# A change to a kernel

A Trainium2 kernel in raw Bass for eight cores. Each change is traced through the code before it is run; then its result is given, and at the end why.

## The inputs

From the reference program:

~~~python
D_MODEL = 1024
BATCH = 4
SEQ = 4096
DEPTH = 4
DEC_BATCH = 8
DEC_SEQ = 32
PAST_LEN = 2048
CHUNK = 64
N_MIXERS = 4
EXPAND = 2
D_INNER = EXPAND * D_MODEL
MLP_BLOCK = 128
MLP_GROUPS = 8
MLP_GROUP_W = D_INNER // MLP_GROUPS
SCONV_W = 3
CCONV_W = 31
POOL_WINDOWS = (2, 4, 8, 16)
POOL_GROUPS = len(POOL_WINDOWS)
POOL_GROUP_W = D_INNER // POOL_GROUPS
POOL_HIST = max(POOL_WINDOWS) - 1
EPS = 1e-6
kernel_name = "hybrid_streaming_encoder_step"
def setup_inputs(seed: int = 0) -> dict:
    key = jax.random.key(seed)
    ks = jax.random.split(key, 32)
    f32 = jnp.float32
    D, E = D_MODEL, D_INNER
    def nrm(k, shape, scale=1.0):
        return jax.random.normal(k, shape, f32) * scale
    return {
        "x_prompt": nrm(ks[0], (BATCH, SEQ, D)),
        "x_sample": nrm(ks[1], (DEC_BATCH, DEC_SEQ, D)),
        "state_conv_b": nrm(ks[2], (DEC_BATCH, SCONV_W - 1, E)),
        "state_conv_c": nrm(ks[3], (DEC_BATCH, CCONV_W - 1, E), 0.5),
        "state_pool_d": nrm(ks[4], (DEC_BATCH, POOL_HIST, E)),
        "c_prompt": nrm(ks[5], (BATCH, D)),
        "c_sample": nrm(ks[6], (DEC_BATCH, D)),
        "w_ada": nrm(ks[7], (DEPTH, D, 3 * D), 0.5 * D ** -0.5),
        "b_ada": nrm(ks[8], (DEPTH, 3 * D), 0.02),
        "g_norm": 1.0 + nrm(ks[9], (DEPTH, D), 0.02),
        "w_in_a": nrm(ks[10], (D, 3 * E), D ** -0.5),
        "ln_a_g": 1.0 + nrm(ks[11], (E,), 0.02),
        "ln_a_b": nrm(ks[12], (E,), 0.02),
        "w_s_a": nrm(ks[13], (MLP_GROUPS, MLP_BLOCK, MLP_BLOCK), MLP_BLOCK ** -0.5),
        "b_s_a": 1.0 + nrm(ks[14], (MLP_GROUPS, MLP_BLOCK), 0.02),
        "w_out_a": nrm(ks[15], (E, D), E ** -0.5),
        "w_in_b": nrm(ks[16], (D, 4 * E), D ** -0.5),
        "w_conv_b": nrm(ks[17], (SCONV_W, E), SCONV_W ** -0.5),
        "w_out_b": nrm(ks[18], (E, D), E ** -0.5),
        "w_in_c": nrm(ks[19], (D, 3 * E), D ** -0.5),
        "w_conv_c": nrm(ks[20], (CCONV_W, E), CCONV_W ** -0.5),
        "b_conv_c": nrm(ks[21], (E,), 0.02),
        "ln_c_g": 1.0 + nrm(ks[22], (E,), 0.02),
        "ln_c_b": nrm(ks[23], (E,), 0.02),
        "w_out_c": nrm(ks[24], (E, D), E ** -0.5),
        "w_in_d": nrm(ks[25], (D, 2 * E), D ** -0.5),
        "w_pool_d": nrm(ks[26], (POOL_GROUPS, POOL_GROUP_W, POOL_GROUP_W), POOL_GROUP_W ** -0.5),
        "scale_pool_d": 1.0 + nrm(ks[27], (E,), 0.1),
        "w_out_d": nrm(ks[28], (E, D), E ** -0.5),
        "g_final": 1.0 + nrm(ks[29], (D,), 0.02),
    }
~~~

## The kernel

This version passes the check below. Parts that the changes do not touch are left out, as marked.

~~~python
import numpy as np
import concourse.bass as bass
import concourse.mybir as mybir
from concourse.bass_utils import run_bass_kernel_spmd
F32 = mybir.dt.float32
BF16 = mybir.dt.bfloat16
ALU = mybir.AluOpType
AF = mybir.ActivationFunctionType
AX = mybir.AxisListType.X
XY = mybir.AxisListType.XY
D = 1024
E = 2048
# ... lines 13 to 16 left out
NCOL = (HALO + NPA, NPA + 32)
# ... lines 18 to 22 left out
GW = 1120
# ... lines 24 to 40 left out
def v3(v, a):
    return v.rearrange("p (a b) -> p a b", a=a)
# ... lines 43 to 46 left out
        self.sem = nc.alloc_semaphore(name)
# ... lines 48 to 50 left out
    def tick(self, *key, by=1):
        self.n += by
        self.at[key] = self.n
        return by
    def __getitem__(self, key):
        return self.known.get(key if isinstance(key, tuple) else (key,), 1)
class Pair:
    def __init__(self, known):
        self.turn = 0
        self.slot = {}
# ... lines 61 to 63 left out
    def take(self, key):
        self.turn ^= 1
        self.slot[key] = self.turn
        before = self.held.get(self.turn)
        self.held[self.turn] = key
        return self.turn, before
    def of(self, key):
        return self.known["slot"].get(key, 0)
    def emptied(self, key, signals):
        name, value = self.known["out"].get(key, ("act", 1))
        return signals[name].sem, value
class Ring:
    def __init__(self, nc, known):
        self.sem = [nc.alloc_semaphore("ring_%d" % i) for i in range(NSLOT)]
# ... lines 78 to 83 left out
    def drop(self, spec, value):
        self.log.append(("drop", spec))
        self.left[spec] = value
    def layout(self):
        order = [s for what, s in self.log if what == "ask"]
        free, place, count, after, k = list(range(NSLOT)), {}, [0] * NSLOT, {}, 0
# ... lines 90 to 104 left out
    def slot(self, spec):
        return self.plan["place"].get(spec, (0, 16))[0]
# ... lines 107 to 112 left out
def build_program(known):
    nc = bass.Bass("TRN2", target_bir_lowering=False)
    def din(name, shape):
        return nc.dram_tensor(name, list(shape), F32, kind="ExternalInput").ap()
    def dout(name, shape):
        return nc.dram_tensor(name, list(shape), F32, kind="ExternalOutput").ap()
# ... lines 119 to 121 left out
    for l, nm, nt in ((0, "a", 24), (1, "b", 32), (2, "c", 24), (3, "d", 16)):
        w_dram["in%d" % l] = din("w_in_" + nm, [nt, 128, 2048])
    for l, nm in enumerate("abcd"):
        w_dram["out%d" % l] = din("w_out_" + nm, [8, 128, 2048])
    w_dram["pool"] = din("w_pool_d", [4, 128, 2048])
    w_dram["wT"] = din("w_pv_t", [8, 128, 2048])
    w_dram["wpv"] = nc.dram_tensor("w_fold", [8, 128, 2048], BF16).ap()
# ... lines 129 to 132 left out
    wrep_d = din("wrep", [128, 1024])
    ln_a_gb = din("ln_a_gb", [2, E])
    yp = dout("yp", [8, 128, 2048])
# ... lines 136 to 141 stand in the diff
        st_out[l] = (dout(nm + "_p", [128, 16 * HIST[l]]), dout(nm + "_s", [128, 16 * HIST[l]]))
    counts = known["counts"]
    pe = Signal(nc, "pe", counts)
# ... lines 145 to 148 left out
    ps = Pair(known["psum"])
    ring = Ring(nc, known["ring"])
    dma_sem = {}
    def landing(name):
        if name not in dma_sem:
            dma_sem[name] = nc.alloc_semaphore("in_" + name)
        return dma_sem[name]
# ... lines 156 to 183 left out
    sel = sb("sel", 128)
# ... lines 185 to 190 left out
    stat = sb("stat", 36)
# ... lines 192 to 198 left out
    neghalf = stat[:, 20:21]
    def tf(lo, n):
        assert lo + n <= TMPW
        return tmp[:, lo:lo + n]
# ... lines 203 to 205 left out
    PS = nc.alloc_psum_tensor("ps", [128, 4096], F32)[:, :]
    PSB = v3(PS, 8)
# ... lines 208 to 211 left out
    def ring_ap(spec):
        i = ring.slot(spec)
        return ringT[:, i * 2048:(i + 1) * 2048]
    def whole(g, sl, late=False):
        return PSB[:, 3 * sl:3 * sl + 3, 0:span(g, late)[1] // 3]
    def pieces(g, sl, late=False):
        W = span(g, late)[1] // 3
# ... lines 219 to 250 left out
    fx = stat[:, 0:16]
# ... lines 252 to 266 left out
    MEAN, RST, TT, FM, FV = 4544, 5632, (3456, 6720, 7808), 8896, 9280
    def geo2(g):
        NI = NCOL[g]
        NC = span(g, True)[1]
        WB = NC if g == 0 else NC + 30
        return NI, NC, NI - NC, NC // 2, WB // 2, WB // 2 + 12
# ... lines 273 to 295 left out
    def tensor(h):
# ... lines 297 to 301 left out
        def slot(key):
            sl, before = ps.take(key)
            if before is not None:
                h.wait_ge(*ps.emptied(before, signals))
            return sl
        def steps(sl, W, pairs_, first=True, last=True):
# ... lines 308 to 339 left out
        def norm_bc(g, l):
            W = norm_span(g, l)[2]
# ... lines 342 to 382 left out
        def phase0(g):
# ... lines 384 to 459 left out
            def sample_stats():
                h.wait_ge(dve.sem, dve["mix", 1, 2, 3])
                h.wait_ge(act.sem, act["ssq"])
                h.matmul(PSB[:, 7, 0:2], lhsT=qsum, rhs=stat[:, SO:SO + 2], start=True, stop=True).then_inc(pe.sem, pe.tick("sst"))
# ... lines 464 to 505 left out
        def phase1(g):
            for it in range(8):
# ... lines 508 to 512 left out
                for ci in range(2):
                    c = 2 * it + ci
                    for j, nm in enumerate(("cg", "hv", "z1", "bg")):
                        if c or j > 1:
                            w = weights(specs[j]) if ci == 0 else ring_ap(specs[j])
                            inproj((nm, g, c), g, v3(w, 8), ci)
                for sp, nm in zip(specs, ("cg", "hv", "z1", "bg")):
                    ring.drop(sp, pe.at[nm, g, 2 * it + 1])
                ada_hook(1, g, it)
        def fold(q, k):
# ... lines 523 to 529 left out
            sl = slot(("fold", q, k))
# ... lines 531 to 539 left out
                                       start=(cc == 0), stop=(cc == 3))
            ins.then_inc(pe.sem, pe.tick("fold", q, k))
            if k == 3:
                for sp in wspec + ospec:
# ... lines 544 to 550 stand in the diff
                R = v3(tb(RBUF[ci], 4480), 8)
                wd = conv_taps(ci).rearrange("p (j b m) -> p j b m", j=8, b=4)
                h.wait_ge(dve.sem, dve["wd", g, c])
                h.wait_ge(landing("shift_sp%d" % ci), 96 * (8 * g + c // 2 + 1))
# ... lines 555 to 557 left out
                        for j in range(4):
                            ins = h.matmul(PSB[32 * j:32 * j + 32, 3 * sl + bk_, at:at + n], lhsT=wd[:, 4 * hf + j, b, :],
                                           rhs=R[:, 4 * hf + j, 4 * b + m0:4 * b + m0 + n], start=(b == 0 and at == 0), stop=(b == 3), skip_group_check=True)
                ins.then_inc(pe.sem, pe.tick("cv", g, c))
# ... lines 562 to 568 stand in the diff
            def ztile(c):
                spec = ("in2", 16 + c // 2, g)
                w = v3(weights(spec) if c % 2 == 0 else ring_ap(spec), 8)
# ... lines 572 to 584 stand in the diff
                    ring.ask(sp)
                if i == 0:
                    inproj_pair(2, [("ag", g, 0), ("a", g, 0)], g, [(specs[1], 0), (specs[0], 0)])
                else:
                    for nm, sp in (("ag", specs[1]), ("a", specs[0])):
                        w = weights(sp) if i % 2 == 0 else ring_ap(sp)
                        inproj((nm, g, i), g, v3(w, 8), i % 2)
                if i % 2 == 1:
                    for sp, nm in zip(specs, ("a", "ag")):
                        ring.drop(sp, pe.at[nm, g, i])
# ... lines 595 to 609 left out
            sums(13)
            fold(qa, 3)
            sums(14)
# ... lines 613 to 622 stand in the diff
                    ztile(c + 4)
                    ada_hook(2, g, c + 4)
                    if c + 4 in (7, 9, 11):
                        fold(qb, (c - 1) // 2)
        def phase3(g):
            for j, c in enumerate(CORDER3):
# ... lines 629 to 633 left out
                else:
                    for nm, sp in (("pv", specs[0]), ("z3", specs[1])):
                        w = weights(sp) if j % 2 == 0 else ring_ap(sp)
                        inproj((nm, g, c), g, v3(w, 8), c % 2, late=True)
                if j % 2 == 1:
                    for sp, nm in zip(specs, ("pv", "z3")):
                        ring.drop(sp, pe.at[nm, g, c])
# ... lines 641 to 654 left out
        def out_phase(l, g):
            W = span(g, l > 1)[1] // 3
# ... lines 657 to 677 left out
            for d in range(8):
                if d >= 2:
                    w = v3(weights(specs[d]), 16)
                    sl = slot(("o", l, g, d))
# ... lines 682 to 686 left out
        def last_out():
# ... lines 688 to 721 left out
            def bc(q):
                h.wait_ge(act.sem, act["lroot", q])
                h.wait_ge(dve.sem, dve["lapp", q - 1, 7] if q else dve["var", 0, 4])
                h.matmul(PSB[:, 6, 0:WL], lhsT=sel, rhs=bd_l, start=True, stop=True).then_inc(pe.sem, pe.tick("lbc", q))
# ... lines 726 to 755 left out
    def scalar(h):
        def warm(fn, key):
            h.activation(out=stat[:, 22:23], in_=neghalf, func=fn).then_inc(act.sem, act.tick("warm", key))
# ... lines 759 to 761 left out
        def root(g, l):
            q96 = tf(QD, norm_span(g, l)[2])[0:96, :]
            h.wait_ge(dve.sem, dve["rec", g, l])
            h.activation(out=q96, in_=q96, func=AF.Sqrt).then_inc(act.sem, act.tick("root", g, l))
        def bc_out(g, l):
            _, n, W = norm_span(g, l)
            sl = ps.of(("nbc", g, l))
            h.wait_ge(pe.sem, pe["nbc", g, l])
            h.activation(out=v3(tf(RB, n), 3), in_=PSB[:, 3 * sl:3 * sl + 3, 0:W], func=AF.Copy).then_inc(act.sem, act.tick("bc", g, l))
            ps.out[("nbc", g, l)] = ("act", act.n)
        def ada_out(l, part, scr):
            h.wait_ge(pe.sem, pe["ada", l, part])
            h.activation(out=tf(scr, 256), in_=PSB[:, 6, 0:256], func=AF.Copy).then_inc(act.sem, act.tick("ada", l, part))
# ... lines 775 to 778 left out
        def phase0(g):
            for c in range(16):
                sl = ps.of(("u", g, c))
# ... lines 782 to 788 left out
            def front(bi):
                so = (bi % 2) * 10
                b0 = first_bank if bi == 0 else 0
                for hf in range(2):
# ... lines 793 to 800 left out
                    h.activation(out=gv, in_=PS[:, b0 * 512 + hf * 1024:b0 * 512 + (hf + 1) * 1024], func=AF.Gelu,
                                 accum_out=stat[:, so + hf:so + hf + 1]).then_inc(act.sem, act.tick("vg", g, bi, hf))
# ... lines 803 to 805 left out
                    h.activation(out=tb(JK, 1024), in_=gv, func=AF.Square,
                                 accum_out=stat[:, so + 2 + hf * 6:so + 3 + hf * 6]).then_inc(act.sem, act.tick("vsq", g, bi, hf))
                    if bi == nb - 1 and hf == 0:
                        scale_w(bi - 1)
            def scale_w(bi):
# ... lines 811 to 813 left out
                h.activation(out=wr, in_=W32, func=AF.Copy, scale=stat[:, (bi % 2) * 10 + 6:(bi % 2) * 10 + 7]).then_inc(act.sem, act.tick("wr", g, bi))
            def sample_front():
                h.wait_ge(pe.sem, pe["sv"])
                h.activation(out=gvs, in_=PSB[:, 2, :], func=AF.Gelu, accum_out=stat[:, SO:SO + 1]).then_inc(act.sem, act.tick("sg"))
                h.wait_ge(act.sem, act.n)
                h.activation(out=tb(JK, 512), in_=gvs, func=AF.Square, accum_out=stat[:, SO + 1:SO + 2]).then_inc(act.sem, act.tick("ssq"))
            def sample_scale():
                h.wait_ge(landing("wss"), 64)
                h.wait_ge(pool.sem, pool["rsS"])
                h.activation(out=wrs, in_=w32s, func=AF.Copy, scale=stat[:, SO + 6:SO + 7]).then_inc(act.sem, act.tick("wrs"))
# ... lines 824 to 833 left out
            for c in range(16):
                z, nz = zt0(g, c)
                sl = ps.of(("z0", g, c))
# ... lines 837 to 847 left out
        def phase1(g):
            NC = NCOL[g]
            for c in range(16):
                CG = cut1(c)[0]
                sl = ps.of(("cg", g, c))
# ... lines 853 to 855 left out
                h.activation(out=v3(tf(CG, NC), 3), in_=whole(g, sl), func=AF.Copy).then_inc(act.sem, act.tick("cg", g, c))
                ps.out[("cg", g, c)] = ("act", act.n)
                sl = ps.of(("z1", g, c))
                h.wait_ge(pe.sem, pe["z1", g, c])
                h.activation(out=v3(ysT[:, c, 0:NC], 3), in_=whole(g, sl), func=AF.Silu).then_inc(act.sem, act.tick("z1", g, c))
                ps.out[("z1", g, c)] = ("act", act.n)
                if c % 2:
# ... lines 863 to 869 stand in the diff
                    h.wait_ge(dve.sem, dve["glu" if g else "gl", g, c - 1])
                h.wait_ge(pe.sem, pe["ag", g, c])
                h.activation(out=v3(tf(SIG, NI), 3), in_=whole(g, sl), func=AF.Sigmoid).then_inc(act.sem, act.tick("sig", g, c))
                ps.out[("ag", g, c)] = ("act", act.n)
            def square2(c):
# ... lines 875 to 878 left out
                h.activation(out=tb(SQ, NC), in_=ysT[:, c, 0:NC], func=AF.Square).then_inc(act.sem, act.tick("sq2", g, c))
            def conv_out(c):
                ci = c % 2
                sl = ps.of(("cv", g, c))
# ... lines 883 to 892 left out
            def z_out(c):
                sl = ps.of(("z2", g, c))
                if c >= 6:
                    h.wait_ge(dve.sem, dve["ys", 2, g, c - 6])
# ... lines 897 to 907 stand in the diff
                h.activation(out=ysT[:, c, 0:NC].rearrange("p (m r) -> p r m", r=2), in_=v3(t, 2), func=AF.Silu,
                             scale=prmT[:, c, 4:5], bias=prmT[:, c, 5:6]).then_inc(act.sem, act.tick("n2", g, c))
            def fold_out(q, k):
                sl = ps.of(("fold", q, k))
                h.wait_ge(pe.sem, pe["fold", q, k])
                for hf in range(2):
                    o = v3(ring_ap(("fold", 2 * q + hf)), 8)[:, 2 * k:2 * k + 2, :]
                    h.activation(out=o, in_=PSB[:, 3 * sl:3 * sl + 2, 256 * hf:256 * hf + 256], func=AF.Copy).then_inc(act.sem, act.tick("fold", q, k, hf))
# ... lines 916 to 930 left out
            z_out(1)
            conv_out(15)
            square2(14)
# ... lines 934 to 945 stand in the diff
            for c in range(2, 16):
                if c + 4 < 16:
                    z_out(c + 4)
# ... lines 949 to 952 left out
        def phase3(g):
            NC = span(g, True)[1]
            wd = H3 + (NC if g == 0 else NC + H3)
            for j, c in enumerate(CORDER3):
# ... lines 957 to 961 left out
                if g == 1:
                    h.activation(out=pv[:, 0:H3], in_=outP[3][:, c, :], func=AF.Copy).then_inc(act.sem, act.tick("hist", c))
                    h.activation(out=pv[:, H3 + NPA:2 * H3 + NPA], in_=stT[:, c, HS[3]:HS[3] + H3], func=AF.Copy).then_inc(act.sem, act.tick("hist", c, 1))
                sl = ps.of(("pv", g, c))
                h.wait_ge(pe.sem, pe["pv", g, c])
                for src, cc, n, nb, smp in pieces(g, sl, True):
                    h.activation(out=shp(pv[:, H3 + cc + smp * H3:H3 + cc + smp * H3 + n], nb), in_=src, func=AF.Copy).then_inc(act.sem, act.tick("pv", g, c))
                ps.out[("pv", g, c)] = ("act", act.n)
                sl = ps.of(("z3", g, c))
                h.wait_ge(pe.sem, pe["z3", g, c])
                h.activation(out=v3(ysT[:, c, 0:NC], 3), in_=whole(g, sl, True), func=AF.Silu).then_inc(act.sem, act.tick("ys3z", g, c))
                ps.out[("z3", g, c)] = ("act", act.n)
                if j % 2:
                    ada_hook(3, g, j // 2)
                    if g == 1 and j // 2 in (2, 4):
                        p = j // 2 // 2 - 1
                        h.wait_ge(pe.sem, pe["rows", p])
                        h.activation(out=pooled[:, 256 * p:256 * p + 256], in_=PSB[:, 6 + p, 0:256], func=AF.Copy).then_inc(act.sem, act.tick("rows", p))
# ... lines 980 to 989 left out
        def last_out():
            for d in range(8):
                square(0, 4, d)
            for u in range(28):
# ... lines 994 to 999 left out
                if u >= 10 and (u - 10) % 8 == 0:
                    q = (u - 10) // 8
                    h.wait_ge(dve.sem, dve["lspread", q])
                    h.activation(out=bd_l, in_=bd_l, func=AF.Sqrt).then_inc(act.sem, act.tick("lroot", q))
# ... lines 1004 to 1017 left out
        h.activation(out=rs_f, in_=PS[:, 0:1024], func=AF.Copy, scale=32.0).then_inc(act.sem, act.tick("rsf"))
        h.activation(out=rss_f, in_=PSB[:, 2, 0:256], func=AF.Copy, scale=32.0).then_inc(act.sem, act.tick("rssf"))
# ... lines 1020 to 1030 left out
    def vector(h):
        def rec(g, l):
            W = norm_span(g, l)[2]
# ... lines 1034 to 1038 left out
        def scale(g, l, d):
            c0, n, _ = norm_span(g, l)
            h.tensor_tensor(out=hT[:, d, c0:c0 + n], in0=xt[g][:, d, c0:c0 + n], in1=tf(RB, n), op=ALU.mult).then_inc(dve.sem, dve.tick("hs", g, l, d))
        def modulate(g, l, d):
# ... lines 1043 to 1045 left out
            for a, b, sq_ in [(c0, c0 + n, 0)] if g == 0 else [(0, NPA, 0), (NPA, NPA + 32, 1)]:
                h.tensor_scalar(out=hT[:, d, a:b], in0=hT[:, d, a:b], scalar1=gs[:, d, sq_:sq_ + 1], scalar2=mv[:, d, sq_:sq_ + 1],
                                op0=ALU.mult, op1=ALU.add).then_inc(dve.sem, dve.tick("h", g, l, d))
        def ada_add(l, part):
            mv = modv(l)
            src = PSB[:, 7, 0:256].rearrange("p (b q r) -> p q b r", b=2, q=4)
            h.wait_ge(pe.sem, pe["adat", l, part])
            for sq_ in range(2):
                h.tensor_tensor(out=mv[:, 8 * part:8 * part + 8, sq_].rearrange("p (q b) -> p q b", q=4), in0=src[:, :, :, sq_],
                                in1=badaT[:, 8 * part:8 * part + 8, l].rearrange("p (q b) -> p q b", q=4), op=ALU.add).then_inc(dve.sem, dve.tick("mod", l, part))
                if part == 1:
                    h.wait_ge(dve.sem, dve.n)
                    h.scalar_tensor_tensor(out=gsv(l)[:, :, sq_], in0=mv[:, 8:16, sq_], scalar=1.0, in1=gnT[:, :, l],
                                           op0=ALU.add, op1=ALU.mult).then_inc(dve.sem, dve.tick("gs", l))
# ... lines 1060 to 1063 left out
        def mix_bias():
# ... lines 1065 to 1067 left out
            mk = stat[:, 24:36]
# ... lines 1069 to 1076 left out
            def split(src, a, b, key):
                h.wait_ge(dve.sem, dve.n)
                h.tensor_copy(out=a, in_=src).then_inc(dve.sem, dve.tick("hi", key))
                h.wait_ge(dve.sem, dve.n)
                h.tensor_tensor(out=b, in0=src, in1=a, op=ALU.subtract).then_inc(dve.sem, dve.tick("lo", key))
            def rows(out, mh, ml, n, first, key):
                h.wait_ge(dve.sem, dve.n)
                if first:
                    h.tensor_scalar_mul(out=out, in0=hi[:, 0:n], scalar1=mc(mh)).then_inc(dve.sem, dve.tick("row", key, mh))
                else:
                    h.scalar_tensor_tensor(out=out, in0=hi[:, 0:n], scalar=mc(mh), in1=out, op0=ALU.mult, op1=ALU.add).then_inc(dve.sem, dve.tick("row", key, mh))
                h.wait_ge(dve.sem, dve.n)
                h.scalar_tensor_tensor(out=out, in0=lo[:, 0:n], scalar=mc(ml), in1=out, op0=ALU.mult, op1=ALU.add).then_inc(dve.sem, dve.tick("row", key, ml))
# ... lines 1090 to 1097 left out
            for i in range(4):
# ... lines 1099 to 1101 left out
                else:
                    h.scalar_tensor_tensor(out=oL, in0=big4[:, :, i, :], scalar=mc(8 + i), in1=oL, op0=ALU.mult, op1=ALU.add).then_inc(
# ... lines 1104 to 1121 left out
        def phase0(g):
# ... lines 1123 to 1128 left out
            def row_stats(bi):
                so = (bi % 2) * 10
                st = lambda i: stat[:, so + i:so + i + 1]
                h.wait_ge(act.sem, act["vsq", g, bi, 1])
                h.tensor_scalar(out=st(3), in0=st(0), scalar1=st(1), scalar2=1.0 / E, op0=ALU.add, op1=ALU.mult).then_inc(dve.sem, dve.tick("st3", g, bi))
                h.tensor_scalar(out=st(8), in0=st(8), scalar1=st(2), scalar2=None, op0=ALU.add).then_inc(dve.sem, dve.tick("st8", g, bi))
                h.wait_ge(dve.sem, dve["st3", g, bi])
                h.tensor_scalar(out=st(4), in0=st(3), scalar1=st(3), scalar2=-EPS, op0=ALU.mult, op1=ALU.add).then_inc(dve.sem, dve.tick("st4", g, bi))
                h.wait_ge(dve.sem, dve.n)
                h.scalar_tensor_tensor(out=st(5), in0=st(8), scalar=1.0 / E, in1=st(4), op0=ALU.mult, op1=ALU.subtract).then_inc(dve.sem, dve.tick("st5", g, bi))
                if g == 0 and bi == 0:
                    h.wait_ge(landing("ln"), 16)
                for hf in range(2):
                    h.scalar_tensor_tensor(out=vn[:, hf * 1024:(hf + 1) * 1024], in0=gvh(bi, hf), scalar=st(3), in1=gbc[:, hf * 1024:(hf + 1) * 1024],
                                           op0=ALU.subtract, op1=ALU.mult).then_inc(dve.sem, dve.tick("vn", g, bi, hf))
            def gate_u(key, oc, no):
                for bk_ in range(4):
                    y = ysT[:, 4 * bk_:4 * bk_ + 4, oc:oc + no]
                    h.wait_ge(pe.sem, pe["mix", g, key, bk_] if key != "s" else pe["mix", 1, "s", 3])
                    h.tensor_tensor(out=y, in0=v3(PSB[:, 4 + bk_, :], 4)[:, :, 0:no], in1=y, op=ALU.mult).then_inc(dve.sem, dve.tick("mix", g, key, bk_))
            def back(bi):
                gate_u(bi, blocks[bi][1], blocks[bi][2])
            def sample_stats():
                st = lambda i: stat[:, SO + i:SO + i + 1]
                h.wait_ge(pe.sem, pe["sst"])
                h.tensor_scalar(out=st(3), in0=PSB[:, 7, 0:1], scalar1=1.0 / E, scalar2=None, op0=ALU.mult).then_inc(dve.sem, dve.tick("s3"))
                h.tensor_scalar(out=st(8), in0=PSB[:, 7, 1:2], scalar1=1.0 / E, scalar2=EPS, op0=ALU.mult, op1=ALU.add).then_inc(dve.sem, dve.tick("s8"))
                h.wait_ge(dve.sem, dve["s3"])
                h.tensor_scalar(out=st(4), in0=st(3), scalar1=st(3), scalar2=None, op0=ALU.mult).then_inc(dve.sem, dve.tick("s4"))
                h.wait_ge(dve.sem, dve.n)
                h.tensor_scalar(out=st(5), in0=st(8), scalar1=st(4), scalar2=None, op0=ALU.subtract).then_inc(dve.sem, dve.tick("s5"))
                for q in range(4):
                    r = slice(32 * q, 32 * q + 32)
                    h.scalar_tensor_tensor(out=vns[r, :], in0=gvs[r, :], scalar=stat[r, SO + 3:SO + 4], in1=gbc[r, 512 * q:512 * q + 512],
                                           op0=ALU.subtract, op1=ALU.mult).then_inc(dve.sem, dve.tick("vns", q))
            def vrows_work():
                h.wait_ge(pool.sem, pool["rsS"])
                h.tensor_scalar(out=gvs, in0=gvs, scalar1=stat[:, SO + 3:SO + 4], scalar2=stat[:, SO + 6:SO + 7],
                                op0=ALU.subtract, op1=ALU.mult).then_inc(dve.sem, dve.tick("vr0"))
                for q in range(4):
                    r = slice(32 * q, 32 * q + 32)
                    h.wait_ge(dve.sem, dve.n)
                    h.tensor_tensor(out=gvs[r, :], in0=gvs[r, :], in1=gbc[r, 512 * q:512 * q + 512], op=ALU.mult).then_inc(dve.sem, dve.tick("vr1", q))
# ... lines 1172 to 1186 left out
            for c in range(16):
# ... lines 1188 to 1191 left out
                h.tensor_tensor(out=ysT[:, c, 0:NCOL[g]], in0=ysT[:, c, 0:NCOL[g]], in1=z, op=ALU.mult).then_inc(dve.sem, dve.tick("ys", 0, g, c))
# ... lines 1193 to 1199 left out
        def phase1(g):
            NC = NCOL[g]
            H = 2
            wd = NC if g == 0 else NC + H
            for c in range(16):
# ... lines 1205 to 1211 left out
                sl = ps.of(("hv", g, c))
                h.wait_ge(act.sem, act["cg", g, c])
                h.wait_ge(pe.sem, pe["hv", g, c])
                for src, cc, n, nb, smp in pieces(g, sl):
                    h.tensor_tensor(out=shp(p[:, H + cc + smp * H:H + cc + smp * H + n], nb), in0=shp(tf(CG + cc, n), nb), in1=src,
                                    op=ALU.mult).then_inc(dve.sem, dve.tick("hv", g, c))
                ps.out[("hv", g, c)] = ("dve", dve.n)
                if g == 0:
# ... lines 1220 to 1224 left out
                    h.tensor_copy(out=outP[1][:, c, :], in_=p[:, NC:NC + H]).then_inc(dve.sem, dve.tick("pt", g, c))
                else:
                    h.wait_ge(dve.sem, dve.n)
                    h.tensor_copy(out=outP[1][:, c, :], in_=p[:, NPA:NPA + H]).then_inc(dve.sem, dve.tick("cb_p", c))
                    h.tensor_copy(out=outS[1][:, c, :], in_=p[:, NC + H:NC + 2 * H]).then_inc(dve.sem, dve.tick("cb_s", c))
                h.tensor_scalar_mul(out=a[:, 0:wd], in0=p[:, 2:2 + wd], scalar1=prmT[:, c, 2:3]).then_inc(dve.sem, dve.tick("t2", g, c))
                for k in (1, 0):
                    h.wait_ge(dve.sem, dve.n)
                    h.scalar_tensor_tensor(out=a[:, 0:wd], in0=p[:, k:k + wd], scalar=prmT[:, c, k:k + 1], in1=a[:, 0:wd],
                                           op0=ALU.mult, op1=ALU.add).then_inc(dve.sem, dve.tick("tap", g, c, k))
                sl = ps.of(("bg", g, c))
                h.wait_ge(pe.sem, pe["bg", g, c])
                h.wait_ge(dve.sem, dve.n)
                for src, cc, n, nb, smp in pieces(g, sl):
                    h.tensor_tensor(out=shp(tf(CG + cc, n), nb), in0=shp(a[:, cc + smp * H:cc + smp * H + n], nb), in1=src,
                                    op=ALU.mult).then_inc(dve.sem, dve.tick("bg", g, c))
                ps.out[("bg", g, c)] = ("dve", dve.n)
                h.wait_ge(act.sem, act["z1", g, c])
                h.wait_ge(dve.sem, dve.n)
                h.tensor_tensor(out=ysT[:, c, 0:NC], in0=ysT[:, c, 0:NC], in1=tf(CG, NC), op=ALU.mult).then_inc(dve.sem, dve.tick("ys", 1, g, c))
                if c % 2:
# ... lines 1246 to 1252 stand in the diff
            if g == 0:
                h.tensor_copy(out=hist3, in_=stT[:, :, HS[3]:HS[3] + 15]).then_inc(dve.sem, dve.tick("hist3"))
            def glu(c):
                ci = c % 2
                G = tb(GB[ci], GW)
# ... lines 1258 to 1266 left out
                sl = ps.of(("a", g, c))
                h.wait_ge(act.sem, act["sig", g, c])
                h.wait_ge(pe.sem, pe["a", g, c])
                for src, cc, n, nb, smp in pieces(g, sl):
                    h.tensor_tensor(out=even_odd(G, H + cc + smp * H, n, nb), in0=pairs(tf(SIG + cc, n), nb), in1=pairs(src, nb),
                                    op=ALU.mult).then_inc(dve.sem, dve.tick("gl", g, c))
# ... lines 1273 to 1278 left out
                else:
                    t = NPA - 2 * (NI // 3)
                    h.tensor_tensor(out=outP[2][:, c, :], in0=tf(SIG + NPA - H, H), in1=PSB[:, 3 * sl + 2, t - H:t], op=ALU.mult).then_inc(dve.sem, dve.tick("cc_p", c))
                    h.tensor_tensor(out=outS[2][:, c, :], in0=tf(SIG + NI - H, H), in1=PSB[:, 3 * sl + 2, NI // 3 - H:NI // 3], op=ALU.mult).then_inc(
                        dve.sem, dve.tick("glu", g, c))
                    ps.out[("a", g, c)] = ("dve", dve.n)
            def taps(c):
                ci = c % 2
                wd = conv_taps(ci).rearrange("p (a m r) -> p a m r", a=32, r=2)
                mk = bass.AP(dmask.tensor, dmask.offset, [list(dmask.ap[0]), [0, 32], [1, 16], [0, 2]])
                wt = wrepT[:, c, :]
                wt = bass.AP(wt.tensor, wt.offset, [list(wt.ap[0]), [2, 32], [0, 16], [1, 2]])
# ... lines 1291 to 1294 left out
                h.tensor_tensor(out=wd, in0=mk, in1=wt, op=ALU.mult).then_inc(dve.sem, dve.tick("wd", g, c))
            def fold_out(q, k, eng):
                sl = ps.of(("fold", q, k))
# ... lines 1298 to 1302 left out
                    for hf in range(2):
                        o = v3(ring_ap(("fold", 2 * q + hf)), 8)[:, 2 * k:2 * k + 2, :]
                        h.tensor_copy(out=o, in_=PSB[:, 3 * sl:3 * sl + 2, 256 * hf:256 * hf + 256]).then_inc(dve.sem, dve.tick("fold", q, k, hf))
                if k == 0:
# ... lines 1307 to 1334 stand in the diff
                y = ysT[:, c, 0:NC]
                h.wait_ge(act.sem, act["n2", g, c])
                h.tensor_tensor(out=y, in0=y, in1=tb(ZS[c % 6], NC), op=ALU.mult).then_inc(dve.sem, dve.tick("ys", 2, g, c))
            for i in range(16):
# ... lines 1339 to 1361 left out
        def phase3(g):
            NC = span(g, True)[1]
            HL = HALO - LATE
            wd = H3 + (NC if g == 0 else NC + H3)
# ... lines 1366 to 1372 left out
            for j, c in enumerate(CORDER3):
# ... lines 1374 to 1378 left out
                if g == 0:
                    h.tensor_scalar_mul(out=pv[:, HL:HL + H3], in0=pv[:, HL:HL + H3], scalar1=maskc[:, 0:1]).then_inc(dve.sem, dve.tick("pvm", c))
                    h.wait_ge(dve.sem, dve.n)
                    h.tensor_copy(out=outP[3][:, c, :], in_=pv[:, NC:NC + H3]).then_inc(dve.sem, dve.tick("pvt", c))
# ... lines 1383 to 1385 left out
                else:
                    h.tensor_tensor_scan(out=cur, data0=pv, data1=pad[:, PD - win:PD - win + wd], initial=0.0, op0=ALU.add, op1=ALU.subtract).then_inc(
                        dve.sem, dve.tick("sum", g, j))
                dl = tf(DL[j % 2], NC)
                h.wait_ge(dve.sem, dve.n)
                for a, n, sh in ([(0, NC, 0)] if g == 0 else [(0, NPA, 0), (NPA, 32, H3)]):
                    h.scalar_tensor_tensor(out=dl[:, a:a + n], in0=cur[:, H3 + a + sh:H3 + a + sh + n], scalar=1.0 / win,
                                           in1=pv[:, H3 + a + sh:H3 + a + sh + n], op0=ALU.mult, op1=ALU.subtract).then_inc(dve.sem, dve.tick("dl", g, j))
                if g == 0:
                    h.tensor_tensor(out=fx, in0=cur[:, H3 + HL:H3 + HL + 16], in1=invc[:, gq * 16:(gq + 1) * 16], op=ALU.mult).then_inc(dve.sem, dve.tick("fx", j))
                    h.wait_ge(dve.sem, dve.n)
                    h.tensor_tensor(out=dl[:, HL:HL + 16], in0=fx, in1=pv[:, H3 + HL:H3 + HL + 16], op=ALU.subtract).then_inc(dve.sem, dve.tick("dl", g, j))
# ... lines 1398 to 1401 left out
                h.scalar_tensor_tensor(out=ysT[:, c, 0:NC], in0=dl, scalar=prmT[:, c, 6:7], in1=ysT[:, c, 0:NC], op0=ALU.mult, op1=ALU.mult).then_inc(
                    dve.sem, dve.tick("ys", 3, g, c))
        def out_phase(l, g):
            gate = modv(l)
            xo, nc_ = span(g, l > 1)
            W = nc_ // 3
            gn, ln, lag = norm_of(l, g)
            plan = apply_plan(lag)
            if g == 1:
                h.tensor_tensor(out=gdiff, in0=gate[:, 16:24, 1], in1=gate[:, 16:24, 0], op=ALU.subtract).then_inc(dve.sem, dve.tick("gdiff", l))
            for d in range(8):
                x = xt[g]
                sl = ps.of(("o", l, g, d))
                xv = v3(x[:, d, xo:xo + nc_], 3)
                h.wait_ge(pe.sem, pe["o", l, g, d])
                h.scalar_tensor_tensor(out=xv, in0=PSB[:, 3 * sl:3 * sl + 3, 0:W], scalar=gate[:, 16 + d, 0:1], in1=xv,
                                       op0=ALU.mult, op1=ALU.add).then_inc(dve.sem, dve.tick("x", l, g, d))
                if g == 1:
                    xs = x[:, d, NPA:NPA + 32]
                    h.wait_ge(dve.sem, dve.n)
                    h.scalar_tensor_tensor(out=xs, in0=PSB[:, 3 * sl + 2, W - 32:W], scalar=gdiff[:, d:d + 1], in1=xs,
                                           op0=ALU.mult, op1=ALU.add).then_inc(dve.sem, dve.tick("x", l, g, d))
# ... lines 1424 to 1431 left out
        def last_out():
# ... lines 1433 to 1435 left out
            def residual(u):
# ... lines 1437 to 1439 left out
                for a, b, sq_ in ([(0, WL, 0)] if q < 2 else [(0, WL - 32, 0), (WL - 32, WL, 1)]):
                    xs = x[:, d, q * WL + a:q * WL + b]
                    h.scalar_tensor_tensor(out=xs, in0=PSB[:, bank, a:b], scalar=gate[:, 16 + d, sq_:sq_ + 1], in1=xs,
                                           op0=ALU.mult, op1=ALU.add).then_inc(dve.sem, dve.tick("res", u))
                ps.out[("l", u - u % 3)] = ("dve", dve.n)
            def rstd(q):
# ... lines 1446 to 1452 left out
                h.tensor_tensor(out=v3(bd_l, 4), in0=bass.AP(sd_l.tensor, sd_l.offset, [list(sd_l.ap[0]), [0, 4], [1, QL]]),
                                in1=bass.AP(mk_l.tensor, mk_l.offset, [list(mk_l.ap[0]), [1, 4], [0, QL]]), op=ALU.mult).then_inc(dve.sem, dve.tick("lspread", q))
            def apply(q, d):
                xs = x[:, d, q * WL:(q + 1) * WL]
                h.wait_ge(pe.sem, pe["lbc", q])
                h.scalar_tensor_tensor(out=xs, in0=xs, scalar=gfT[:, d:d + 1], in1=PSB[:, 6, 0:WL], op0=ALU.mult, op1=ALU.mult).then_inc(
                    dve.sem, dve.tick("lapp", q, d))
            def apply_a(d):
# ... lines 1461 to 1464 left out
                h.scalar_tensor_tensor(out=xs, in0=xs, scalar=gfT[:, d:d + 1], in1=tf(RB, n), op0=ALU.mult, op1=ALU.mult).then_inc(dve.sem, dve.tick("ya", d))
            for u in range(28):
                if u < 24:
# ... lines 1468 to 1471 left out
                    if u >= 10 and (u - 10) % 8 == 0:
                        rstd((u - 10) // 8)
# ... lines 1474 to 1484 left out
        h.memset(sel, 1.0 / 32).then_inc(dve.sem, dve.tick("sel"))
# ... lines 1486 to 1512 left out
    def gpsimd(h):
        def refill(spec, sig=None, value=None):
# ... lines 1515 to 1528 left out
        def phase0(g):
# ... lines 1530 to 1533 left out
            def rsqrt(bi):
                so = (bi % 2) * 10
                h.wait_ge(dve.sem, dve["st5", g, bi])
                h.tensor_tensor(out=stat[:, so + 6:so + 7], in0=stat[:, so + 5:so + 6], in1=neghalf, op=ALU.pow).then_inc(pool.sem, pool.tick("rs", g, bi))
            for bi in range(nb):
                if g == 1 and bi == 4:
                    h.wait_ge(dve.sem, dve["s5"])
                    h.tensor_tensor(out=stat[:, SO + 6:SO + 7], in0=stat[:, SO + 5:SO + 6], in1=neghalf, op=ALU.pow).then_inc(pool.sem, pool.tick("rsS"))
# ... lines 1542 to 1560 left out
        def fold_end(q):
# ... lines 1562 to 1564 left out
            for hf in range(2):
                for nxt in ring.after(ospec[hf]):
                    h.wait_ge(landing("folded%d" % hf), 16 * (4 - q))
                    i = ring.slot(nxt)
# ... lines 1569 to 1571 left out
        def phase2(g):
            NI, NC, CO, HC, WC, RW = geo2(g)
# ... lines 1574 to 1576 left out
            for i in range(16):
# ... lines 1578 to 1583 left out
                G = tb(GB[ci], GW)
# ... lines 1585 to 1587 left out
                for n in range(6, 16):
                    r, j = divmod(n, 8)
                    src = G[16 * j:16 * j + 16, r * GW // 2 + CO // 2:r * GW // 2 + CO // 2 + RW]
                    h.dma_start(out=R[64 * r:64 * r + 64, j, 0:RW], in_=bass.AP(src.tensor, src.offset, [list(src.ap[0]), [1, 4], [1, RW]])).then_inc(
# ... lines 1592 to 1627 left out
    def sync(h):
        def phase0(g):
            if g == 0:
# ... lines 1631 to 1634 left out
                h.wait_ge(dve.sem, dve["row", "sb", 4])
# ... lines 1636 to 1650 left out
        def spread_norm(gn, ln):
# ... lines 1652 to 1656 left out
            row = nrow_d[k, :, 0:W]
            h.dma_start(out=v3(tf(RB, n), 3), in_=bass.AP(row.tensor, row.offset, [[0, 128], [384, 3], [1, W]])).then_inc(landing("norm"), 16)
# ... lines 1659 to 1663 left out
        def phase2(g):
            NI, NC, CO, HC, WC, RW = geo2(g)
            def spread(i):
                ci = i % 2
                R = v3(tb(RBUF[ci], 4480), 8)
                G = tb(GB[ci], GW)
# ... lines 1670 to 1672 left out
                for j in range(6):
                    src = G[16 * j:16 * j + 16, CO // 2:CO // 2 + RW]
                    h.dma_start(out=R[0:64, j, 0:RW], in_=bass.AP(src.tensor, src.offset, [list(src.ap[0]), [1, 4], [1, RW]])).then_inc(
                        landing("shift_sp%d" % ci), 16)
            def gather(c):
                ci = c % 2
                Y = v3(tb(YB[ci], 2 * HC), 2)
# ... lines 1680 to 1685 stand in the diff
                    gather(i - 2)
            gather(14)
            qa, qb = FOLDS[g]
            gather(15)
# ... lines 1690 to 1695 stand in the diff
        def last_out():
            for u in range(24):
                if u >= 12 and (u - 12) % 8 < 4:
# ... lines 1699 to 1743 left out
    notes["psum"] = {"slot": ps.slot, "out": ps.out}
    notes["ring"] = ring.layout()
    return nc, notes
def kernel(**inp):
# ... lines 1748 to 1756 left out
    for nm in "bcd":
        shared["w_in_" + nm] = w_tiles(f("w_in_" + nm), 256)
    for nm in "abcd":
        shared["w_out_" + nm] = w_tiles(f("w_out_" + nm), 128)
# ... lines 1761 to 1802 left out
    blank = {"counts": {}, "psum": {"slot": {}, "out": {}}, "ring": {"place": {}, "after": {}, "left": {}}, "first_bank": {}, "bank": {}}
# ... lines 1804 to 1821 left out
~~~

## The check

Each version is built for the chip and then run in the instruction-level simulator with its race detector on. The run must end, and the outputs must be finite and agree with the reference within bounds. A version can fail by a data race, a semaphore race, a deadlock, NaN or inf, wrong values, a read of memory that it has not written, or a refusal by the build. The simulator fills memory that was never written with NaN and refuses most reads of bytes that still belong to an earlier tile.

## Change 1, to the kernel above

~~~diff
--- before.py
+++ after.py
@@ -136,6 +136,7 @@
     ysm = dout("ysm", [8, 128, 32])
     vrows = dout("vrows", [32, E])
     nrow_d = nc.dram_tensor("norm_rows", [8, 3, 384], F32).ap()
+    stat_d = nc.dram_tensor("stat_rows", [4, 4, 264], F32).ap()
     st_out = {}
     pd_o = dout("pd", [128, 512])
     for l, nm in ((1, "cb"), (2, "cc")):
@@ -544,7 +545,7 @@
                     ring.drop(sp, pe.n)
         def phase2(g):
             NI, NC, CO, HC, WC, RW = geo2(g)
-            W = NC // 3
+            W = NC // 4
             def conv(c):
                 ci = c % 2
                 sl = slot(("cv", g, c))
@@ -562,7 +563,7 @@
             def sums(c):
                 h.wait_ge(act.sem, act["sq2", g, c])
                 for src, b in ((ysT[:, c, 0:NC], 6), (tb(SQ, NC), 7)):
-                    for q in range(3):
+                    for q in range(4):
                         ins = h.matmul(PSB[32 * q:32 * q + 32, b, 0:W], lhsT=onesE, rhs=src[:, q * W:(q + 1) * W],
                                        start=(c == 0), stop=(c == 15), skip_group_check=True)
                 ins.then_inc(pe.sem, pe.tick("sum2", g, c))
@@ -572,13 +573,6 @@
                 inproj(("z2", g, c), g, w, c % 2, late=True)
                 if c % 2:
                     ring.drop(spec, pe.n)
-            def bcast(nm, src_o, sig, val):
-                sl = slot((nm, g))
-                h.wait_ge(sig.sem, val)
-                for q in range(3):
-                    ins = h.matmul(PSB[:, 3 * sl + q, 0:W], lhsT=sel[32 * q:32 * q + 32, :], rhs=tf(src_o, W)[32 * q:32 * q + 32, :],
-                                   start=True, stop=True)
-                ins.then_inc(pe.sem, pe.tick(nm, g))
             for i in range(16):
                 specs = [("in2", i // 2, g), ("in2", 8 + i // 2, g)]
                 for sp in specs:
@@ -613,10 +607,8 @@
             ztile(2)
             sums(15)
             ztile(3)
-            bcast("mean", FM, dve, dve["mean", g])
             ztile(4)
             fold(qb, 0)
-            bcast("rstd", FV, act, act["root2", g])
             ztile(5)
             for c in range(2, 16):
                 if c + 4 < 16:
@@ -863,7 +855,7 @@
                     ada_hook(1, g, c // 2)
         def phase2(g):
             NI, NC, CO, HC, WC, RW = geo2(g)
-            W = NC // 3
+            W = NC // 4
             def sigmoid(c):
                 sl = ps.of(("ag", g, c))
                 if c:
@@ -897,11 +889,6 @@
                 h.wait_ge(pe.sem, pe["z2", g, c])
                 h.activation(out=v3(tb(ZS[c % 6], NC), 3), in_=whole(g, sl, True), func=AF.Silu).then_inc(act.sem, act.tick("z2", g, c))
                 ps.out[("z2", g, c)] = ("act", act.n)
-            def bc2(nm, dst):
-                sl = ps.of((nm, g))
-                h.wait_ge(pe.sem, pe[nm, g])
-                h.activation(out=v3(tf(dst, NC), 3), in_=PSB[:, 3 * sl:3 * sl + 3, 0:W], func=AF.Copy).then_inc(act.sem, act.tick(nm, g))
-                ps.out[(nm, g)] = ("act", act.n)
             def norm_silu(c):
                 t = tf(TT[c % 3], NC)
                 h.wait_ge(dve.sem, dve["n2", g, c])
@@ -934,12 +921,10 @@
             square2(15)
             z_out(2)
             z_out(3)
-            bc2("mean", MEAN)
             h.wait_ge(dve.sem, dve["var", g])
-            h.activation(out=tf(FV, W)[0:96, :], in_=tf(FV, W)[0:96, :], func=AF.Sqrt).then_inc(act.sem, act.tick("root2", g))
+            h.activation(out=tf(FV, W), in_=tf(FV, W), func=AF.Sqrt).then_inc(act.sem, act.tick("root2", g))
             warm(AF.Silu, ("z2", g))
             z_out(4)
-            bc2("rstd", RST)
             norm_silu(0)
             z_out(5)
             norm_silu(1)
@@ -1246,7 +1231,7 @@
                     ada_hook(1, g, c // 2)
         def phase2(g):
             NI, NC, CO, HC, WC, RW = geo2(g)
-            W = NC // 3
+            W = NC // 4
             H = 30
             for q in range(2):
                 h.memset(tb(GB[q], GW), 0.0).then_inc(dve.sem, dve.tick("g0", g, q))
@@ -1307,28 +1292,28 @@
                     h.tensor_copy(out=stT[:, 4 * q:4 * q + 4, HS[3]:HS[3] + 15], in_=v3(PSB[:, 3 * sl + 2, 0:64], 4)[:, :, 0:15]).then_inc(dve.sem, dve.tick("sh3", q))
                 if eng == "dve":
                     ps.out[("fold", q, k)] = ("dve", dve.n)
-            m, v = tf(FM, W)[0:96, :], tf(FV, W)[0:96, :]
+            m, v = tf(FM, W), tf(FV, W)
             def variance():
                 h.wait_ge(pe.sem, pe["sum2", g, 15])
-                h.tensor_copy(out=m, in_=PSB[0:96, 6, 0:W]).then_inc(dve.sem, dve.tick("mean", g))
+                h.tensor_copy(out=m, in_=PSB[:, 6, 0:W]).then_inc(dve.sem, dve.tick("mean", g))
                 h.wait_ge(dve.sem, dve.n)
                 h.tensor_tensor(out=v, in0=m, in1=m, op=ALU.mult).then_inc(dve.sem, dve.tick("m2", g))
                 h.wait_ge(dve.sem, dve.n)
-                h.scalar_tensor_tensor(out=v, in0=PSB[0:96, 7, 0:W], scalar=1.0, in1=v, op0=ALU.mult, op1=ALU.subtract).then_inc(dve.sem, dve.tick("v1", g))
+                h.scalar_tensor_tensor(out=v, in0=PSB[:, 7, 0:W], scalar=1.0, in1=v, op0=ALU.mult, op1=ALU.subtract).then_inc(dve.sem, dve.tick("v1", g))
                 h.wait_ge(dve.sem, dve.n)
                 h.tensor_scalar(out=v, in0=v, scalar1=0.0, scalar2=EPS, op0=ALU.max, op1=ALU.add).then_inc(dve.sem, dve.tick("v2", g))
                 h.wait_ge(dve.sem, dve.n)
                 h.reciprocal(out=v, in_=v).then_inc(dve.sem, dve.tick("var", g))
             def center(c):
                 if c == 0:
-                    h.wait_ge(act.sem, act["mean", g])
+                    h.wait_ge(landing("stat"), 32 * g + 16)
                 if c >= 3:
                     h.wait_ge(act.sem, act["n2", g, c - 3])
                 h.tensor_tensor(out=tf(TT[c % 3], NC), in0=ysT[:, c, 0:NC], in1=tf(MEAN, NC), op=ALU.subtract).then_inc(dve.sem, dve.tick("ctr", g, c))
             def normalise(c):
                 t = tf(TT[c % 3], NC)
                 if c == 0:
-                    h.wait_ge(act.sem, act["rstd", g])
+                    h.wait_ge(landing("stat"), 32 * g + 32)
                 h.wait_ge(dve.sem, dve["ctr", g, c])
                 h.tensor_tensor(out=t, in0=t, in1=tf(RST, NC), op=ALU.mult).then_inc(dve.sem, dve.tick("n2", g, c))
             def product(c):
@@ -1680,6 +1665,12 @@
                 h.wait_ge(act.sem, act["cv", g, c])
                 for hf in range(2):
                     h.dma_start(out=v3(ysT[64 * hf:64 * hf + 64, c, 0:NC], 2), in_=Y[:, hf, :]).then_inc(landing("back%d" % ci), 16)
+            def spread_stat(k, src, dst, sig, value):
+                h.wait_ge(sig.sem, value)
+                row = stat_d[k, :, 0:NC // 4]
+                h.dma_start(out=row, in_=tf(src, NC // 4)[0:128:32, :]).then_inc(landing("stat_row"), 16)
+                h.wait_ge(landing("stat_row"), 16 * k + 16)
+                h.dma_start(out=v3(tf(dst, NC), 4), in_=bass.AP(row.tensor, row.offset, [[0, 128], [264, 4], [1, NC // 4]])).then_inc(landing("stat"), 16)
             for i in range(16):
                 spread(i)
                 if i >= 2:
@@ -1690,6 +1681,8 @@
             for hf in range(2):
                 h.wait_ge(dve.sem, dve["fold", qa, 3, hf])
                 h.dma_start(out=w_dram["wpv"][2 * qa + hf], in_=ring_ap(("fold", 2 * qa + hf))).then_inc(landing("folded%d" % hf), 16)
+            spread_stat(2 * g, FM, MEAN, dve, dve["mean", g])
+            spread_stat(2 * g + 1, FV, RST, act, act["root2", g])
             for hf in range(2):
                 h.wait_ge(act.sem, act["fold", qb, 3, hf])
                 h.dma_start(out=w_dram["wpv"][2 * qb + hf], in_=ring_ap(("fold", 2 * qb + hf))).then_inc(landing("folded%d" % hf), 16)
~~~

### Trace

1. The diff in order.
 - `stat_d` is a new DRAM tensor [4, 4, 264] in F32.
 - PE `phase2`: W goes from NC // 3 to NC // 4, `sums` runs q over 0..3 in banks 6 and 7, and `bcast` with its two calls goes.
 - ACT `phase2`: W changes, `bc2` and its two calls go, and the root covers all 128 partitions of FV.
 - DVE `phase2`: W changes, `m` and `v` grow from 96 to 128 partitions, and `center(0)` and `normalise(0)` wait on `landing("stat")`.
 - Sync: `spread_stat` is new, with semaphores `stat_row` and `stat`, and is called twice per g after the `folded` stores of qa.

2. Shapes. `yp` has 2048 columns over two groups, which points to NPA = 1024, so g = 1 has NC = 1056 and W = 264. That equals the row length of `stat_d`. For g = 0 the halo constants are left out. The destination view `v3(tf(dst, NC), 4)` needs NC divisible by 4, and the printed lines do not contradict that. MEAN 4544 + 1056 = 5600 is below RST 5632. FM 8896 + 264 = 9160 is below FV 9280.

3. Is `PSB[32 * q:32 * q + 32, b, 0:W]` with q = 3 legal? The output starts at partition 96, a column tile position. `conv` already writes `PSB[32 * j:32 * j + 32, ...]` with j up to 3. Each quadrant has its own zero region, and start is set only at c = 0, so q = 3 does not disturb q = 0..2. W = 264 fits in a 512-word bank. `variance` reads `PSB[:, 6, 0:W]` and `PSB[:, 7, 0:W]`, all four quadrants now written. Each VectorE instruction has one PSUM tensor input. These are sound.

4. Which waits left with `bcast`? On PE it held `dve["mean", g]` and `act["root2", g]`, and so kept PE off banks 6 and 7 until `variance` had read them. Can `ada_hook(2, g, 6)`, should it put an `ada` result in bank 6, now arrive too early? Slots are now taken in the order z2 A, z3 B, z4 A, fold(qb, 0) B, z5 A, z6 B. `ztile(5)` waits until z4 is emptied. ACT's `z_out(4)` follows `h.wait_ge(dve.sem, dve["var", g])`, and "var" comes after both PSUM reads. That chain orders PE after `variance`, and the first hook printed there follows `ztile(6)`.

5. Could the altered slot order deadlock? Before the change z5 inherited the slot of fold(qb, 0). Now z6 does, which asks for that emptying later than before. ACT empties nothing for it between `square2(15)` and `z_out(5)`, so the old order already needed it emptied from elsewhere. `ztile(5)` needs `z_out(4)`, which needs "var", which needs `sum2` at c = 15, already issued. No cycle appears.

6. Does sync reach `spread_stat`? It first waits on `dve["fold", qa, 3, hf]`. If DVE did that copy after `center(0)`, the two would wait on each other. In the old order PE ran fold(qa, 3), then at least `ztile(2)` and `ztile(3)`, then the mean broadcast. The second take after the fold had to wait until it was emptied, so the DVE copy had to precede `center(0)`. The cycle is excluded. `dve["mean", g]` and `act["root2", g]` do not depend on the stat loads either.

7. The DRAM round trip: `h.dma_start(out=row, ...)` increments `stat_row`, and sync waits for `16 * k + 16` with k = 0, 1, 2, 3 in order. Each `stat_row` store is waited for before the next one is issued, so these values are exact, and the load cannot read its row of `stat_d` before it is written. The source `tf(src, NC // 4)[0:128:32, :]` has four partitions stepped in dim 0, and the destination keeps partitions in dim 0.

8. Is MEAN free when the load overwrites it? `dve["mean", g]` follows `sum2` at c = 15, so PE's reads of SQ are done, and every earlier DVE tick is counted too. The waits inside `square2` are left out, so its tie to the gather DMAs is not visible. FM and FV are read by the stores, whose completion lies on the chain to `center(0)` and `normalise(0)`, so the later rewrite in g = 1 is ordered.

9. Now the `stat` semaphore at g = 0. Load k = 0 fills MEAN and adds 16. Sync does not wait for it. It goes on to `h.wait_ge(sig.sem, value)` with `act["root2", 0]`, stores FV, waits `stat_row` >= 32, and issues load k = 1 into RST, which adds 16 to the same `stat`. `center(0)` waits for `stat` >= 16. Can both loads be in flight at once? root2 hangs on "var", not on `center`, and the `stat_row` wait covers only the stores. Nothing printed makes load 1 wait for load 0.

10. Does queue order close this? Both loads are issued from SP. The Trainium skill's DMA page states that completion is not FIFO per issuing engine, that a DMA's 16 increments come from engines finishing independently, and that two DMAs in flight on one semaphore let a wait for the first pass on the second's increments. So `stat` >= 16 can be met by increments from the RST load while parts of MEAN have not landed. `normalise(0)` at 32 takes the full total and is sound.

11. At g = 1 the same holds at 48: loads 2 and 3 are both possible sources. Loads 0 and 1 are complete by then, since g = 0's `normalise(0)` took 32 before `dve["mean", 1]`. By contrast the kernel's own streams split semaphores by parity, such as `landing("back%d" % ci)` and `landing("shift_sp%d" % ci)`.

12. Weighing: arithmetic, PSUM and slot order come out sound. The remaining fault is the shared `stat` semaphore with an intermediate wait at 32 * g + 16, first met at `center(0)` of g = 0. The unsynchronised MEAN read is its consequence, so a report of a semaphore race is expected first. The doubt is whether the detector credits the two loads with queue order.

Verdict before the run: it fails with a semaphore race (chance of passing: 23 in 100).

### Result

The version failed with a semaphore race.

~~~text
SemaphoreRace: SP (I-22898) increments semaphore 145:in_stat from 16 to 32 and is not ordered after DVE (I-20482)'s wait for it >= 16, which can be met by SP (I-22894) (incremented it to 16) and also by this update: on hardware the wait may pass after either.
~~~

## Trying a fix

Steps 9 and 10 found this. SP I-22894 is load k = 0 into MEAN, taking `in_stat` to 16; SP I-22898 is load k = 1 into RST, taking it to 32; DVE I-20482 is the wait of `center(0)`. Step 11's wait at 48 repeats the slip.

~~~diff
--- before.py
+++ after.py
@@ -1307,5 +1307,5 @@
             def center(c):
                 if c == 0:
-                    h.wait_ge(landing("stat"), 32 * g + 16)
+                    h.wait_ge(landing("stat0"), 16 * g + 16)
                 if c >= 3:
                     h.wait_ge(act.sem, act["n2", g, c - 3])
@@ -1314,5 +1314,5 @@
                 t = tf(TT[c % 3], NC)
                 if c == 0:
-                    h.wait_ge(landing("stat"), 32 * g + 32)
+                    h.wait_ge(landing("stat1"), 16 * g + 16)
                 h.wait_ge(dve.sem, dve["ctr", g, c])
                 h.tensor_tensor(out=t, in0=t, in1=tf(RST, NC), op=ALU.mult).then_inc(dve.sem, dve.tick("n2", g, c))
@@ -1671,5 +1671,5 @@
                 h.dma_start(out=row, in_=tf(src, NC // 4)[0:128:32, :]).then_inc(landing("stat_row"), 16)
                 h.wait_ge(landing("stat_row"), 16 * k + 16)
-                h.dma_start(out=v3(tf(dst, NC), 4), in_=bass.AP(row.tensor, row.offset, [[0, 128], [264, 4], [1, NC // 4]])).then_inc(landing("stat"), 16)
+                h.dma_start(out=v3(tf(dst, NC), 4), in_=bass.AP(row.tensor, row.offset, [[0, 128], [264, 4], [1, NC // 4]])).then_inc(landing("stat%d" % (k % 2)), 16)
             for i in range(16):
                 spread(i)
~~~

MEAN loads count on `stat0`, RST loads on `stat1`, 16 per g. The g = 1 loads follow `dve["mean", 1]` and `act["root2", 1]`, both after g = 0's waits in DVE order, so neither semaphore has two loads open. One more semaphore is used, at number 145 or above of 256. The risk left is a buffer conflict over MEAN or RST, or a wrong value, that the first report hid; it looks small. Chance of passing: 85 in 100.

The patched version passed the check.

The pass confirms that one count per destination removes the report at g = 0 and lets g = 1 run clean; the patched version was not run on a chip. The patch cures the fault: the two loads of a group may still overlap, and nothing of the change is given up. `act["root2", 1]` is an ACT tick, and follows g = 0's DVE waits through `dve["var", 1]`. The three edits were tested together.

## Why change 1 failed

The deciding rule is on the Trainium skill's DMA page: a DMA's 16 increments come from engines that finish independently, so with two DMAs in flight on one semaphore an intermediate value does not tell which data has landed.

Before the change `bc2` filled MEAN and RST by ACT instructions that ticked `act.sem` in ACT's order, and `center(0)` waited for the tick of its own copy.

A chip could be harmed: early RST increments could release `center(0)` onto a partly landed MEAN (not run).

The trace in hindsight. The forecast was right, and for the right cause. Steps 9 and 10 decided it, and they hold.

Step 2's NPA was inferred from `yp`, step 6's placement of the fold copy was argued from slot order, and step 8 left open the waits inside `square2`. Step 12's doubt is settled: for the wait of `center(0)` the detector grants no queue order to the increments of these two SP loads on one semaphore. The patched version keeps the `sums` widening, the slot order and the `stat_row` chain, and its pass agrees with steps 3 to 7 in the simulator.

To carry over. When DMAs share one completion semaphore, check for each wait below the final total that every DMA it does not count is issued either after the wait has passed or after the DMAs that it counts have completed. One that is ordered after neither races with the wait.
